# A change to a kernel

A Trainium2 kernel in Tile. Each change is traced through the code before it is run; then its result is given, and at the end why.

## The inputs

From the reference program:

~~~python
D_MODEL = 1024
BATCH = 1
SEQ = 1024
DEPTH = 2
N_REC_LAYERS = (DEPTH + 1) // 2
N_ATT_LAYERS = DEPTH // 2
D_A = D_MODEL // 2
A_HEADS = 4
A_BLOCK = D_A // A_HEADS
CONV_WIDTH = 4
CONV_PAD = (2, 1)
RGLRU_C = 8.0
D_B = D_MODEL // 2
B_HEADS = 4
B_DK = D_B // B_HEADS
B_DV = D_B // B_HEADS
CHUNK = 32
REC_IN = 2 * D_A + 5 * D_B
REC_SPLITS = (D_A, 2 * D_A, 2 * D_A + D_B, 2 * D_A + 2 * D_B, 2 * D_A + 3 * D_B, 2 * D_A + 4 * D_B)
HEAD_DIM = 64
N_Q_HEADS = D_MODEL // HEAD_DIM
N_KV_HEADS = 4
GROUP = N_Q_HEADS // N_KV_HEADS
WINDOW = 128
QBLOCK = 128
ROPE_THETA = 10000.0
QKV_OUT = (N_Q_HEADS + 2 * N_KV_HEADS) * HEAD_DIM
D_FF = 4 * D_MODEL
EPS = 1e-6
kernel_name = "hybrid_rglru_hgrn2_swa_encoder"
_first_inputs = setup_inputs
_narrow_inputs = setup_inputs
~~~

The reference program's inputs, by name, type and shape:

~~~text
x: float32 [1, 1024, 1024]
norm_g: float32 [2, 4, 1024]
rec_w_in: float32 [1, 1024, 3584]
rec_conv_w: float32 [1, 4, 512]
rec_conv_b: float32 [1, 512]
rg_w_r: float32 [1, 2, 4, 128, 128]
rg_b_r: float32 [1, 2, 512]
rg_w_i: float32 [1, 2, 4, 128, 128]
rg_b_i: float32 [1, 2, 512]
rg_lambda: float32 [1, 2, 512]
hgrn_lb_logits: float32 [2, 1, 512]
hgrn_norm_g: float32 [1, 512]
rec_w_out: float32 [1, 1024, 1024]
att_w_qkv: float32 [1, 1024, 1536]
att_sinks: float32 [1, 16]
att_w_o: float32 [1, 1024, 1024]
mlp_w1: float32 [2, 1024, 4096]
mlp_w2: float32 [2, 4096, 1024]
~~~

## The kernel

This version passes the check below. Parts that the changes do not touch are left out, as marked.

~~~python
from contextlib import ExitStack, contextmanager
import concourse.bass as bass
import concourse.tile as tile
from concourse import mybir
from concourse.masks import make_identity
from concourse._compat import with_exitstack
F32 = mybir.dt.float32
F32R = mybir.dt.float32r
BF16 = mybir.dt.bfloat16
U32 = mybir.dt.uint32
AF = mybir.ActivationFunctionType
ALU = mybir.AluOpType
AX = mybir.AxisListType
PSUM = bass.MemoryType.PSUM
DRAM = bass.MemoryType.DRAM
P = 128
D = 1024
S = 1024
KT = D // P
NB = S // P
DFF = 4 * D
EPS = 1e-6
DA = D // 2
DB = D // 2
HEADS = 4
HD = 64
NQ = 16
NKV = 4
GRP = NQ // NKV
TINY = 2.0 ** -60
ATT_ORDER = ("K00 Q010 Q000 K01 Q011 Q001 V00 !U00 !U01 !U02 V01 !U03 Q100 !U06 Q110 !U04 "
# ... lines 32 to 34 left out
REC_ORDER = ("X0 X1 L0 X2 A3 L1 X3 G0 L2 L3 V0 Q1 Q0 Z1 "
             "Z0 S0 z0 s0 z1 !O0 V1 S1 s1 Z3 Q2 G1 !O1 V2 "
             "Z2 G2 S2 z2 s2 !O2 z3 V3 Q3 S3 G3 s3 O3")
TABLES = {
# ... lines 39 to 42 left out
    AF.Ln: "natural_log_exp_and_others",
    AF.Sqrt: "sqrt_and_others",
}
@with_exitstack
def trunk_kernel(ctx, tc, x, norm_g, rec_w_in, rec_conv_w, rec_conv_b, rg_w_r, rg_b_r, rg_w_i,
# ... lines 48 to 50 left out
    V, A, G, T, Y = nc.vector, nc.scalar, nc.gpsimd, nc.tensor, nc.sync
    cst = ctx.enter_context(tc.tile_pool(name="cst", bufs=1))
    xp = ctx.enter_context(tc.tile_pool(name="xp", bufs=8))
    yp = ctx.enter_context(tc.tile_pool(name="yp", bufs=8))
    wp = ctx.enter_context(tc.tile_pool(name="wp", bufs=2))
    dr = ctx.enter_context(tc.tile_pool(name="dr", bufs=1, space=DRAM))
    ident = cst.tile([P, P], F32, name="ident")
    make_identity(nc, ident)
    psum = ctx.enter_context(tc.tile_pool(name="psum", bufs=1, space=PSUM))
    mm_state = {"n": 0, "att": False}
    def mm_ps(tag="mm"):
        if tag == "mm":
            mm_state["n"] += 1
            tag = "m0" if mm_state["att"] else f"m{mm_state['n'] % 2}"
        elif tag == "s":
            tag = "m1"
        return psum.tile([P, 512], F32, tag=tag, name=tag, bufs=4 if tag == "aux" else 2)
    @contextmanager
    def phase(name, **kw):
        with tc.tile_pool(name=name, bufs=1, **kw) as pool:
            mm_state["att"] = name == "att"
            yield pool
    def split(hi, lo, src, eng=None):
        A.activation(hi, src, AF.Copy)
        (eng or V).tensor_tensor(lo, src, hi, op=ALU.subtract)
    def load_split(dram_view, shape, pool, tag, bufs):
        raw = wp.tile(shape, F32, tag="raw", name="raw")
        Y.dma_start(raw, dram_view)
        both = pool.tile(shape[:1] + [2] + shape[1:], F32R, tag=tag, name=tag + "hl", bufs=bufs)
        hi, lo = both[:, 0], both[:, 1]
        split(hi, lo, raw, G if mm_state.get('pool_lo') else None)
        return hi, lo
    ahead = {}
    def load_w1(w, c0):
        if (id(w.tensor), c0, w.offset) in ahead:
            return ahead.pop((id(w.tensor), c0, w.offset))
        return load_split(w[:, c0:c0 + P].rearrange("(k p) c -> p k c", p=P), [P, KT, P], wp, "w1", 3)
    def prefetch(jobs):
        for w, c0 in jobs:
            ahead[id(w.tensor), c0, w.offset] = load_w1(w, c0)
    def proj(xt, w, half, fine=False):
        xh, xl = xt
        wh, wl = w
        o = mm_ps()
        nw = 256 if fine else 512
        for c0 in range(0, 512, nw):
# ... lines 97 to 102 left out
        return o
    def run_slabs(xt, jobs, fine=False):
        for hf in range(2):
            for w, evac in jobs:
                evac(hf, proj(xt, w, hf, fine))
    def rsqrt_mean(pool, ss, n, cnt, tag, act):
        def small(t):
            return pool.tile([P, n], F32, tag=tag + t, name=t, bufs=3)
        ms, y, e, r = (small(t) for t in "myer")
        V.tensor_scalar(ms, ss, 1.0 / cnt, EPS, op0=ALU.mult, op1=ALU.add)
        act(y, ms, AF.Ln)
        act(y, y, AF.Exp, scale=-0.5)
        V.tensor_tensor(e, y, y, op=ALU.mult)
        V.tensor_tensor(e, e, ms, op=ALU.mult)
        V.tensor_scalar(e, e, -0.5, 1.5, op0=ALU.mult, op1=ALU.add)
        V.tensor_tensor(r, y, e, op=ALU.mult)
        return r
    def rsqrt_neg2(pool, src, tag, junk=None):
        def small(t):
            return pool.tile([P, 1], F32, tag=tag + t, name=t, bufs=3)
        if junk is None:
            junk = pool.tile([P, D], BF16, tag="junk", name="junk", bufs=1)
        ss, ms, sq, y, e, r = (small(t) for t in "amsyer")
        A.activation(junk, src, AF.Square, accum_out=ss)
        V.tensor_scalar(ms, ss, 1.0 / D, EPS, op0=ALU.mult, op1=ALU.add)
        mm_state["sqrt"] = A.activation(sq, ms, AF.Sqrt)
        V.reciprocal(y, sq)
        V.scalar_tensor_tensor(e, y, ms[:, 0:1], y, op0=ALU.mult, op1=ALU.mult)
        V.scalar_tensor_tensor(r, e, -3.0, y, op0=ALU.add, op1=ALU.mult)
        return r
    def x_tile(name, dt=F32R):
        return xp.tile([P, 4, 512], dt, tag="x", name=name)
    class Acts:
        def __init__(self, strassen):
            self.strassen = strassen
            self.h, self.l, self.f = ([[None, None], [None, None]] for _ in range(3))
        def __iter__(self):
            return iter((self.h, self.l))
        def blocks(self, sh):
            for i in range(2):
                if not (self.strassen and sh):
                    self.h[i][sh], self.l[i][sh] = x_tile(f"xh{i}{sh}"), x_tile(f"xl{i}{sh}")
                if self.strassen:
                    self.f[i][sh] = x_tile(f"xf{i}{sh}", F32)
    def load_g(pool, layer, j):
        g = pool.tile([P, D], F32, tag="g", name="g", bufs=2)
        Y.dma_start(g, norm_g[layer, j, :].partition_broadcast(P))
        V.tensor_scalar(g, g, -0.5, None, op0=ALU.mult)
        return g
    def normed(pool, hb, g, hg):
        r = rsqrt_neg2(pool, hb, "rp", hg)
        V.scalar_tensor_tensor(hg, hb, r[:, 0:1], g, op0=ALU.mult, op1=ALU.mult)
    def turned(hg, i):
        pt = mm_ps("aux")
        for k in range(4):
            T.transpose(pt[:, k * P:(k + 1) * P], hg[:, (4 * i + k) * P:(4 * i + k + 1) * P], ident)
        return pt.rearrange("p (k c) -> p k c", k=4)
    def block_cols(b):
        return slice((b % 4) * P, (b % 4) * P + P)
    def prep(hg, xt, b):
        sh, blk = b // 4, block_cols(b)
        if b % 4 == 0:
            xt.blocks(sh)
        for i in range(2):
            p4 = turned(hg, i)
            hi, lo = xt.h[i][sh][:, :, blk], xt.l[i][sh][:, :, blk]
            A.activation(hi, p4, AF.Copy)
            V.tensor_tensor(lo, p4, hi, op=ALU.subtract)
            if xt.strassen:
                A.activation(xt.f[i][sh][:, :, blk], p4, AF.Copy)
    def g2_block(b, hids, ws, evac):
        n3 = 3 * len(hids)
        for c in range(2):
            o = mm_ps()
            n = 0
            for (hh, hl), (wh, wl) in zip(hids, ws):
                for p_, q_ in ((hh, wh), (hh, wl), (hl, wh)):
                    T.matmul(o, p_[:, b * P:(b + 1) * P], q_[:, c * 512:(c + 1) * 512],
                             start=(n == 0), stop=(n == n3 - 1))
                    n += 1
            ins = evac(slice(c * 512, (c + 1) * 512), o)
        return ins
    def make_tail(pool, acc, h_src, h_dst, layer, j_post, nxt, nbuf, mb):
        g_post = load_g(pool, layer, j_post)
        state = {}
        if nxt is not None:
            state["g"] = load_g(pool, *nxt)
            state["xt"] = Acts(nxt[1] == 2)
        def add_norm(b, after):
            m = acc[b]
            hb = pool.tile([P, D], F32, tag="hb", name="hb", bufs=nbuf)
            Y.dma_start(hb, h_src[b * P:(b + 1) * P, :])
            mg = pool.tile([P, D], F32, tag="mg", name="mg", bufs=mb)
            G.tensor_tensor(mg, m, g_post, op=ALU.mult)
            r = rsqrt_neg2(pool, m, "rt")
            ins = V.scalar_tensor_tensor(hb, mg, r[:, 0:1], hb, op0=ALU.mult, op1=ALU.add)
            if after is not None and nxt is None:
                tc.add_manual_dep(ins.ins, after.ins.name,
                                  mybir.DependencyInfo(mybir.DependencyClass.NoSync, mybir.DependencyReason.DATA),
                                  reason="evacuate the next block first")
            Y.dma_start(h_dst[b * P:(b + 1) * P, :], hb)
            if nxt is not None:
                normed(pool, hb, state["g"], m)
        def turn(b):
            if nxt is not None:
                prep(acc[b], state["xt"], b)
        return add_norm, turn, state
    def out_proj(ys, w, h_src, h_dst, layer, nxt, pre):
        hid = {}
        def two(k):
            t = xp.tile([P, 2, S], F32R, tag="x", name=f"hx{k}")
            hid[k] = (t[:, 0, :], t[:, 1, :])
            split(*hid[k], ys[k])
        def load_wo(k, pool, tag, bufs):
            return load_split(w[k * P:(k + 1) * P, :], [P, D], pool, tag, bufs)
        def copy(sl, o):
            return A.activation(acc[b][:, sl], o, AF.Copy)
        def add(sl, o):
            return V.tensor_tensor(acc[b][:, sl], o, acc[b][:, sl], op=ALU.add)
        for k in range(4):
            two(k)
        acc = {b: yp.tile([P, D], F32, tag="y", name=f"acc{b}") for b in range(4, NB)}
        ws = [load_wo(k, wp, "w1", 3) for k in range(3)] + [load_wo(3, xp, "x", 8)]
        for b in range(4, NB):
            g2_block(b, [hid[k] for k in range(4)], ws, copy)
        with phase("op") as pool:
            for k in (4, 5):
                two(k)
            for k in (6, 7):
                hid[k] = tuple(pool.tile([P, S], F32R, tag="hid", name=f"hid{v}", bufs=4) for v in "hl")
                split(*hid[k], ys[k])
            ws += [load_wo(k, pool, "wo", 4) for k in range(4, KT)]
            acc.update({b: yp.tile([P, D], F32, tag="y", name=f"acc{b}") for b in range(4)})
            add_norm, turn, st = make_tail(pool, acc, h_src, h_dst, layer, 1, nxt, 3, 2)
            for b in range(NB):
                if b < 4:
                    ins = g2_block(b, [hid[k] for k in range(KT)], ws, copy)
                else:
                    ins = g2_block(b, [hid[k] for k in range(4, KT)], ws[4:], add)
                if b >= 1:
                    add_norm(b - 1, ins)
                if b == 3:
                    prefetch(pre)
                if b == 4:
                    turn(0)
                if 4 <= b < 7:
                    turn(b - 3)
            add_norm(NB - 1, None)
        return st["xt"], acc
    n_pair = DFF // (2 * P)
    chunk_pairs = [range(1, 5), range(5, 8), range(8, 11), range(11, 14)]
    first_pair, last_pairs = 0, (14, 15)
    hid_d = {2 * p + e: dr.tile([P, S], F32, name=f"hid{2 * p + e}") for p in (first_pair, *last_pairs) for e in range(2)}
    hs_d = [{i: dr.tile([len(ps), P, 512], F32, name=f"hs{c}_{i}") for i in range(1, 8)}
            for c, ps in enumerate(chunk_pairs)]
    place = {p: (c, p - ps[0]) for c, ps in enumerate(chunk_pairs) for p in ps}
    def mlp(xt, hgs, layer, h_src, h_dst, nxt, pre):
        w1, w2 = mlp_w1[layer], mlp_w2[layer]
        f32 = lambda t: t.bitcast(F32)
        def strassen_in(pool):
            raws, ops, sums = {}, {}, {}
            def load(p):
                if p < 2:
                    t = pool.tile([P, KT, 2 * P], F32, tag="x" + "hl"[p] + "_7", name="raw2")
                else:
                    t = xp.tile([P, KT, 2 * P], F32, tag="x", name="raw2")
                Y.dma_start(t, w1[:, 2 * p * P:2 * (p + 1) * P].rearrange("(k p) c -> p k c", p=P))
                raws[p] = [t[:, :, 0:P], t[:, :, P:2 * P]]
            def put(p, i, hl):
                ops[p, i] = hl
            def pre_a(p):
                wh, wl = load_w1(w1, 2 * p * P)
                put(p, 1, (wh[:, 0:4], wl[:, 0:4]))
                put(p, 2, (wh[:, 4:8], wl[:, 4:8]))
            def quarters(p):
                r1, r2 = raws[p]
                return r1[:, 0:4], r1[:, 4:8], r2[:, 0:4], r2[:, 4:8]
            def sums1(p):
                a11, a12, a21, a22 = quarters(p)
                t = wp.tile([P, 2, 4, P], F32, tag="raw", name="s12")
                sums[p, 5], sums[p, 6] = t[:, 0], t[:, 1]
                V.tensor_tensor(t[:, 0], a21, a22, op=ALU.add)
                V.tensor_tensor(t[:, 1], t[:, 0], a11, op=ALU.subtract)
            def sums2(p):
                a11, a12, a21, a22 = quarters(p)
                t = wp.tile([P, 4, P], F32, tag="raw", name="s4")
                sums[p, 3] = t
                V.tensor_tensor(t, a12, sums[p, 6], op=ALU.subtract)
                V.tensor_tensor(a21, a11, a21, op=ALU.subtract)
            def lead_sums(p):
                a11, a12, a21, a22 = quarters(p)
                t = wp.tile([P, 4, P], F32, tag="raw", name="s1")
                sums[p, 5], sums[p, 6], sums[p, 3] = t, a11, a12
                V.tensor_tensor(t, a21, a22, op=ALU.add)
                V.tensor_tensor(a21, a11, a21, op=ALU.subtract)
                V.tensor_tensor(a11, t, a11, op=ALU.subtract)
                V.tensor_tensor(a12, a12, a11, op=ALU.subtract)
            def half(p, e, i, j):
                t = wp.tile([P, 2, KT, P], F32R, tag="w1", name="w1hl", bufs=3)
                h, l = t[:, 0], t[:, 1]
                split(h, l, raws[p][e])
                put(p, i, (h[:, 0:4], l[:, 0:4]))
                put(p, j, (h[:, 4:8], l[:, 4:8]))
            def sum_op(p, i):
                t = pool.tile([P, 2, 4, P], F32R, tag="ws", name="ws", bufs=3)
                split(t[:, 0], t[:, 1], sums.pop((p, i)))
                put(p, i, (t[:, 0], t[:, 1]))
# ... lines 310 to 326 left out
            def act_tiles(i):
                acts[i] = tuple(pool.tile([P, 4, 512], F32R, tag=f"x{v}_{i}", name=f"x{v}_{i}") for v in "hl")
            b11, b21 = xt.f[0][0], xt.f[1][0]
            def turn_far(b):
                blk = block_cols(b)
                h3, l3 = (t[:, :, blk] for t in acts[3])
                p4 = turned(hgs[b], 0)
                V.tensor_tensor(t1[:, :, blk], p4, b11[:, :, blk], op=ALU.subtract)
                p4 = turned(hgs[b], 1)
                A.activation(h3, p4, AF.Copy)
                V.tensor_tensor(l3, p4, h3, op=ALU.subtract)
                V.tensor_tensor(t2[:, :, blk], p4, t1[:, :, blk], op=ALU.subtract)
            def product(o, p, i, first, last):
                (ah, al), (bh, bl) = ops.pop((p, i)), acts[i]
                n = 0
                for k in range(4):
                    for a, b in ((ah, bh), (ah, bl), (al, bh)):
                        T.matmul(o, a[:, k, :], b[:, k, :], start=(first and n == 0), stop=(n == 11),
                                 skip_group_check=not first)
                        n += 1
            banks, temps, outs = {}, {}, {}
            half_s = (slice(0, 512), slice(512, 1024))
            def relu2(p, h, s, src):
                c = outs[p][h][:, half_s[s]]
                A.activation(c, c if src is None else src, AF.Relu)
                A.activation(c, c, AF.Square)
            def p1(p):
                banks[p, "a"] = mm_ps("aux")
                product(banks[p, "a"], p, 1, True, False)
                t = temps[p] = yp.tile([P, S], F32, tag="y", name="u")
                A.activation(t[:, half_s[0]], banks[p, "a"], AF.Copy)
            def p2(p):
                product(banks[p, "a"], p, 2, False, True)
                outs[p] = [yp.tile([P, S], F32, tag="y", name="hid0")]
                relu2(p, 0, 0, banks.pop((p, "a")))
            def store(p):
                t = temps[p]
                u2, u3 = t[:, half_s[0]], t[:, half_s[1]]
                c = lambda h, s: outs[p][h][:, half_s[s]]
                if p not in place:
                    for h in (1, 0):
                        Y.dma_start(hid_d[2 * p + h], outs[p][h])
# ... lines 369 to 371 left out
                s1, s2, s4 = u2, u3, yp.tile([P, 512], F32, tag="y", name="s4")
# ... lines 373 to 378 left out
            def side_by_side(p, i):
                t = temps[p]
                u2, u3 = t[:, half_s[0]], t[:, half_s[1]]
                c = lambda h, s: outs[p][h][:, half_s[s]]
                o = banks[p] if i == 4 else mm_ps({3: "m1", 5: "m0", 6: "aux", 7: "m1"}[i])
                banks[p] = o
                product(o, p, i, i != 4, True)
                if i == 3:
                    A.activation(c(0, 1), o, AF.Copy)
                elif i == 5:
                    outs[p].append(yp.tile([P, S], F32, tag="y", name="hid1"))
# ... lines 390 to 403 left out
            def rest(p, slot):
# ... lines 405 to 407 left out
                if slot == 1:
                    banks[p, "b"] = mm_ps("aux")
                    product(banks[p, "b"], p, 6, True, True)
                    V.tensor_tensor(u2, banks.pop((p, "b")), u2, op=ALU.add)
                elif slot == 3:
                    banks[p, "c"] = mm_ps("m0")
                    product(banks[p, "c"], p, 7, True, False)
                    V.tensor_tensor(u3, banks[p, "c"], u2, op=ALU.add)
                elif slot == 4:
                    banks[p, "d"] = mm_ps("m1")
                    product(banks[p, "d"], p, 5, True, False)
                    outs[p].append(yp.tile([P, S], F32, tag="y", name="hid1"))
                    V.tensor_tensor(c(1, 1), banks[p, "d"], u3, op=ALU.add)
                elif slot == 5:
                    product(banks[p, "c"], p, 4, False, True)
                    V.tensor_tensor(c(1, 0), banks.pop((p, "c")), u2, op=ALU.add)
                    relu2(p, 1, 1, None)
                elif slot == 6:
                    product(banks[p, "d"], p, 3, False, True)
                    V.tensor_tensor(c(0, 1), banks.pop((p, "d")), u2, op=ALU.add)
                    relu2(p, 1, 0, None)
# ... lines 429 to 495 left out
        acc = []
        def plain(js, tiles, first, tail, fill):
            add_norm, turn = tail or (None, None)
            hs, ws = [tiles[j][0] for j in js], [tiles[j][1] for j in js]
            def evac(sl, o):
                dst = acc[b][:, sl]
                if first:
                    return A.activation(dst, o, AF.Copy)
                return V.tensor_tensor(dst, o, dst, op=ALU.add)
# ... lines 505 to 515 left out
        def split_in_place(h, l):
            A.activation(h, f32(l), AF.Copy)
            V.tensor_tensor(l, f32(l), h, op=ALU.subtract)
        def plain_hid(j, t):
            h, l = t[:, 0], t[:, 1]
            Y.dma_start(f32(l), hid_d[j])
            return h, l
        def plain_w2(j, t):
            raw = wp.tile([P, D], F32, tag="raw", name="raw")
            Y.dma_start(raw, w2[j * P:(j + 1) * P, :])
            split(t[:, 0], t[:, 1], raw)
            return t[:, 0], t[:, 1]
        def hl_tile(pool, tag, **kw):
            return pool.tile([P, 2, S], F32R, tag=tag, name=tag + "hl", **kw)
        ORDER = (1, 6, 2, 7, 5, 4, 3)
        def strassen_out(pool):
            qt = pool.tile([P, 4, 512], F32, tag="f", name="q", bufs=6)
            seq = [(c, i) for c in range(len(chunk_pairs)) for i in ORDER]
            src, ops = {}, {}
            def tile_n(where, tag, dt, name, n, **kw):
                return where.tile([P, 4, 512], dt, tag=tag, name=name, **kw)[:, 0:n]
            def fetch(k):
                c, i = seq[k]
                ps = chunk_pairs[c]
                n = len(ps)
                l = tile_n(xp, "x", F32R, "hidl", n)
                Y.dma_start(f32(l), hs_d[c][i].rearrange("n p c -> p n c"))
                ops[k] = [l]
                if i == 1:
                    rows = w2[2 * ps[0] * P:2 * (ps[-1] + 1) * P, :].rearrange("(n e p) d -> e p n d", e=2, p=P)
                    for name, e, d in (("11", 0, 0), ("12", 0, 1), ("22", 1, 1), ("21", 1, 0)):
                        t = src[c, name] = tile_n(pool, "f", F32, "b" + name, n, bufs=6)
                        Y.dma_start(t, rows[e][:, :, d * 512:(d + 1) * 512])
            def prep(k):
                c, i = seq[k]
                n = len(chunk_pairs[c])
                b = lambda name: src[c, name]
                if i == 6:
                    t2 = src[c, "t2"] = tile_n(pool, "f", F32, "t2", n, bufs=6)
                    V.tensor_tensor(b("12"), b("12"), b("11"), op=ALU.subtract)
                    V.tensor_tensor(t2, b("22"), b("12"), op=ALU.subtract)
                l = ops[k][0]
                h = tile_n(xp, "x", F32R, "hidh", n)
                split_in_place(h, l)
                wh = tile_n(wp, "w1", F32R, "w2h", n, bufs=3)
                wl = tile_n(xp, "x", F32R, "w2l", n)
                split(wh, wl, b({1: "11", 6: "t2", 2: "21", 7: "11", 5: "12", 4: "21", 3: "22"}[i]))
                ops[k] = (h, l, wh, wl)
                if i == 6:
                    V.tensor_tensor(b("11"), b("t2"), b("11"), op=ALU.subtract)
                if i == 2:
                    V.tensor_tensor(b("21"), b("21"), b("t2"), op=ALU.subtract)
# ... lines 568 to 590 left out
            def finish():
                for m in range(4):
                    q = qt[:, m, :]
                    V.tensor_tensor(acc[m][:, 512:1024], acc[m][:, 512:1024], q, op=ALU.add)
                for m in range(4):
                    t = acc[4 + m].rearrange("p (e c) -> p e c", e=2)
                    q = qt[:, m:m + 1, :].to_broadcast([P, 2, 512])
                    V.tensor_tensor(t, t, q, op=ALU.add)
# ... lines 599 to 601 left out
        with phase("mlp2", reuse_waits="tile") as pool:
# ... lines 603 to 610 left out
            acc += [yp.tile([P, D], F32, tag="y", name=f"acc{b}") for b in range(NB)]
# ... lines 612 to 616 left out
            def last_ops(j):
                hids[j] = plain_hid(j, hl_tile(pool, "f", bufs=6))
                split_in_place(*hids[j])
                i = js.index(j)
                tiles[j] = hids[j], plain_w2(j, hl_tile(wp, "w1", bufs=3) if i < 2 else hl_tile(pool, "f", bufs=6))
# ... lines 622 to 636 left out
    def rec_mix(xt, r):
        w_in = rec_w_in[r]
        ys = [yp.tile([P, S], F32, tag="y", name=f"y{i}") for i in range(KT)]
        with phase("rec") as pool:
            def small(name, n):
                return pool.tile([P, n], F32, name=name)
            def h512(name, bufs=1):
                return pool.tile([P, 512], F32, tag=name, name=name, bufs=bufs)
            def t4(name, bufs=1, shape=(P, S)):
                return pool.tile(list(shape), F32, tag=name, name=name, bufs=bufs)
# ... lines 647 to 700 left out
            for d in range(2):
                m = pool.tile([P, P], F32, name=f"msk{d}")
# ... lines 703 to 708 left out
            for d in range(2):
                for hf in range(2):
                    a_ = pool.tile([P, 4, P], F32, name=f"att{d}{hf}")
# ... lines 712 to 715 left out
            def link(ins):
                if chain:
                    tc.add_manual_dep(ins.ins, chain[-1].ins.name,
                                      mybir.DependencyInfo(mybir.DependencyClass.NoSync, mybir.DependencyReason.DATA),
                                      reason="activation table order")
                chain.append(ins)
            def tab(out_, in_, func, **kw):
                if TABLES[func] != now[0]:
                    now[0] = TABLES[func]
                    link(A.preload_act_table_set(now[0]))
                link(A.activation(out_, in_, func, **kw))
            halves = [slice(0, 512), slice(512, 1024)]
            def rg_lru(hb, xa):
                wg = pool.tile([P, 2, 2, P], F32, tag="wg", name="wg", bufs=1)
# ... lines 730 to 737 left out
                xh, xl = (pool.tile([P, S], F32R, tag=f"st{v}", name=f"xc{v}", bufs=1) for v in range(2))
                V.tensor_copy(xh, xc)
                V.tensor_tensor(xl, xc, xh, op=ALU.subtract)
                gh, gl = (pool.tile([P, 2, 2, P], F32R, tag=t, name=t, bufs=1) for t in ("kd", "kt"))
# ... lines 742 to 745 left out
                for d, hf in order:
                    c = 4 * d + hb
                    pr, pi = mm_ps("aux"), mm_ps("aux")
                    for i, o in enumerate((pr, pi)):
                        for n, (a_, b_) in enumerate(((gh, xh), (gh, xl), (gl, xh))):
                            T.matmul(o, a_[:, i, d, :], b_[:, halves[hf]], start=(n == 0), stop=(n == 2))
                    rts[d, hf], its[d, hf], ths[d, hf] = h512("sp", 4), h512("km", 4), h512("g2", 4)
                    tab(rts[d, hf], pr, AF.Sigmoid, bias=br[:, c:c + 1])
                    tab(its[d, hf], pi, AF.Sigmoid, bias=bi[:, c:c + 1])
                    tab(ths[d, hf], rts[d, hf], AF.Tanh, scale=ncl[:, c:c + 1])
                    G.tensor_tensor(its[d, hf], its[d, hf], xc[:, halves[hf]], op=ALU.mult)
                for d, hf in order:
                    c = 4 * d + hb
                    e2 = h512("e3")
                    tab(rts[d, hf], rts[d, hf], AF.Exp, scale=cl[:, c:c + 1])
                    V.tensor_tensor(e2, rts[d, hf], rts[d, hf], op=ALU.mult)
                    V.scalar_tensor_tensor(ths[d, hf], e2, 1.0, ths[d, hf], op0=ALU.add, op1=ALU.mult)
                hs = [t4("qs0"), t4("qs1")]
                for i, (d, hf) in enumerate(order):
                    th, at, it, h, sl = ths[d, hf], rts[d, hf], its[d, hf], hs[d], halves[hf]
                    tab(th, th, AF.Sqrt)
                    V.tensor_tensor(it, it, th, op=ALU.mult)
                    if d == 0:
                        init = 0.0 if i % 2 == 0 else h[:, 511:512]
                        V.tensor_tensor_scan(h[:, sl], at, it, initial=init, op0=ALU.mult, op1=ALU.add)
                    else:
                        init = 0.0 if i % 2 == 0 else h[:, 512:513]
                        V.tensor_tensor_scan(h[:, sl][:, ::-1], at[:, ::-1], it[:, ::-1], initial=init,
                                             op0=ALU.mult, op1=ALU.add)
                G.tensor_tensor(hs[0], hs[0], hs[1], op=ALU.add)
                V.tensor_tensor(ys[hb], ys[hb], hs[0], op=ALU.mult)
            def hg_f(c, zps):
                sp, km = h512("sp", 4), h512("km", 4)
                tab(sp, zps, AF.Sigmoid)
                V.tensor_scalar(sp, sp, omlb[:, c:c + 1], lb[:, c:c + 1], op0=ALU.mult, op1=ALU.add)
                V.tensor_scalar(km, sp, -1.0, 1.0, op0=ALU.mult, op1=ALU.add)
                g2 = h512("g2", 4)
                V.tensor_scalar(g2, sp, 1.0 / TINY, 1.0, op0=ALU.mult, op1=ALU.min)
                V.tensor_scalar(sp, sp, TINY, None, op0=ALU.max)
                return sp, km, g2
            def hg_cum(d, sp, g2):
                tab(sp, sp, AF.Ln)
                tab(g2, g2, AF.Ln)
                for s in range(8):
                    u = slice(s * 64, s * 64 + 64)
                    a_, b_ = sp[:, u], g2[:, u]
                    if d:
                        a_, b_ = a_[:, ::-1], b_[:, ::-1]
                    V.tensor_tensor_scan(a_, a_, b_, initial=0.0, op0=ALU.add, op1=ALU.add)
            def hg_dir(d, hf, cc, km, g2, q, v_n, qs, s_all):
                f, l = (0, 1) if d == 0 else (1, 0)
                sl = halves[hf]
                last, mid = (63, 31) if d == 0 else (0, 32)
                c3 = cc.rearrange("p (s t) -> p s t", t=64)
                tb = c3[:, :, last:last + 1].to_broadcast([P, 8, 64])
                mb = c3[:, :, mid:mid + 1].to_broadcast([P, 8, 64])
                e1, d1, e3, e4 = cc, g2, h512("e3"), h512("e4")
                V.tensor_tensor(d1.rearrange("p (s t) -> p s t", t=64), tb, c3, op=ALU.subtract)
                V.tensor_tensor(e3.rearrange("p (s t) -> p s t", t=64), c3, mb, op=ALU.subtract)
                tab(e1, cc, AF.Exp)
                tab(d1, d1, AF.Exp)
                tab(e4, e3, AF.Exp, scale=-1.0)
                tab(e3, e3, AF.Exp)
                v4 = lambda t_: t_.rearrange("p (n s t) -> p n s t", s=2, t=64)
                e14, d14, q4, km4 = v4(e1), v4(d1), v4(q[:, sl]), v4(km)
                lk = pool.tile([P, 2, 4, 64], F32, tag="lk", name="lk", bufs=1)
                q64l, k64f = lk[:, 0], lk[:, 1]
                kd = h512("kd")
                qs4, kd4 = v4(qs[:, sl]), v4(kd)
                et = lambda sub: e14[:, :, sub, last:last + 1].to_broadcast([P, 4, 64])
                V.tensor_tensor(qs4[:, :, f, :], q4[:, :, f, :], e14[:, :, f, :], op=ALU.mult)
# ... lines 817 to 820 left out
                V.tensor_tensor(kd4[:, :, f, :], k64f, et(l), op=ALU.mult)
                V.tensor_tensor(e3, e3, q[:, sl], op=ALU.mult)
                V.tensor_tensor(e4, e4, km, op=ALU.mult)
                dec = pool.tile([P, 4], F32, tag="dec", name="dec", bufs=4)
                V.tensor_tensor(dec, e14[:, :, 0, last], e14[:, :, 1, last], op=ALU.mult)
                pa = mm_ps("aux")
                for n in range(4):
                    o = n * P
                    ff = slice(o + 64 * f, o + 64 * f + 64)
                    ll = slice(o + 64 * l, o + 64 * l + 64)
                    fp, lp = slice(64 * f, 64 * f + 64), slice(64 * l, 64 * l + 64)
                    T.matmul(pa[:, ff], e4[:, o:o + P], e3[:, ff], start=True, stop=True)
                    T.matmul(pa[lp, ll], e4[:, ll], e3[:, ll], start=True, stop=True)
                    T.matmul(pa[fp, ll], k64f[:, n, :], q64l[:, n, :], start=True, stop=True)
                at = att_t[d, hf]
                V.copy_predicated(at, msk[d].rearrange("p (o c) -> p o c", o=1).to_broadcast([P, 4, P]),
                                  pa.rearrange("p (n c) -> p n c", n=4))
                pk = mm_ps("aux")
                for n in range(4):
                    T.transpose(pk[:, n * P:(n + 1) * P], kd[:, n * P:(n + 1) * P], ident)
                kt = h512("kt")
                A.activation(kt, pk, AF.Copy)
                pu = mm_ps("aux")
                order = range(4) if d == 0 else range(3, -1, -1)
                for n in order:
                    T.matmul(pu[:, n * P:(n + 1) * P], kt[:, n * P:(n + 1) * P], v_n[:, 4 * hf + n, :],
                             start=True, stop=True)
                for n in order:
                    nb = 4 * hf + n
                    nx = nb + 1 if d == 0 else nb - 1
                    if not 0 <= nx < NB:
                        continue
                    if nb == (0 if d == 0 else NB - 1):
# ... lines 854 to 860 left out
            def do_q(hd):
                q = qs_[hd] = t4("q", 2)
                def evac(hf, o):
                    A.activation(q[:, halves[hf]], o, AF.Copy)
                run_slabs(xt, [(load_w1(w_in, col(0, hd)), evac)])
            def do_v(hd):
                v_n = vs_[hd] = t4("v_n", 1, (P, NB, P))
                def evac(hf, o):
                    vt = h512("vt", 2)
                    A.activation(vt, o, AF.Copy)
                    pv = mm_ps("aux")
                    for n in range(4):
                        T.transpose(pv[:, n * P:(n + 1) * P], vt[:, n * P:(n + 1) * P], ident)
                    A.activation(v_n[:, 4 * hf:4 * hf + 4, :], pv.rearrange("p (n c) -> p n c", n=4), AF.Copy)
                run_slabs(xt, [(load_w1(w_in, col(3, hd)), evac)])
            def stage1(hd, d):
                w = load_w1(w_in, col(1 + d, hd))
                hfs = (0, 1) if d == 0 else (1, 0)
                for hf in hfs:
                    fs[hd, d, hf] = hg_f(4 * d + hd, proj(xt, w, hf))
                for hf in hfs:
                    hg_cum(d, fs[hd, d, hf][0], fs[hd, d, hf][2])
            def stage2(hd, d):
                dirs[hd, d] = t4(f"qs{d}"), t4(f"st{d}", 1, (P, NB, P))
                for hf in ((0, 1) if d == 0 else (1, 0)):
                    hg_dir(d, hf, *fs.pop((hd, d, hf)), qs_[hd], vs_[hd], *dirs[hd, d])
            def o_final(hd):
                y, v_n = ys[HEADS + hd], vs_[hd]
                for hf in range(2):
                    po = mm_ps("aux")
                    both = h512("vt", 2)
                    V.tensor_tensor(both.rearrange("p (n c) -> p n c", n=4), att_t[0, hf], att_t[1, hf], op=ALU.add)
                    for n in range(4):
# ... lines 894 to 896 left out
                        for d in range(2):
                            qs, st = dirs[hd, d]
                            if nb != (0 if d == 0 else NB - 1):
                                terms.append((qs[:, nb * P:(nb + 1) * P], st[:, nb, :]))
                        for i, (a_, b_) in enumerate(terms):
                            T.matmul(o, a_, b_, start=(i == 0), stop=(i == len(terms) - 1))
                    sq = h512("kt")
                    A.activation(sq, po, AF.Square)
                    ss = pool.tile([P, 4], F32, tag="oss", name="oss", bufs=2)
                    V.tensor_reduce(ss, sq.rearrange("p (n c) -> p n c", n=4), op=ALU.add, axis=AX.X)
                    rr = rsqrt_mean(pool, ss, 4, P, "ro", tab)
                    V.tensor_tensor(sq.rearrange("p (n c) -> p n c", n=4), po.rearrange("p (n c) -> p n c", n=4),
                                    rr.rearrange("p (n o) -> p n o", o=1).to_broadcast([P, 4, P]), op=ALU.mult)
                    pt = mm_ps("aux")
                    for n in range(4):
                        T.transpose(pt[:, n * P:(n + 1) * P], sq[:, n * P:(n + 1) * P], ident)
                    yh = y[:, halves[hf]]
                    V.scalar_tensor_tensor(yh, pt, ng[:, hd:hd + 1], yh, op0=ALU.mult, op1=ALU.mult)
            def gate_a(i):
                def evac(hf, o):
                    tab(ys[i][:, halves[hf]], o, AF.Gelu_apprx_tanh)
                return load_w1(w_in, DA + i * P), evac
            def gate_b(hd):
                def evac(hf, o):
                    yh = ys[HEADS + hd][:, halves[hf]]
                    tab(yh, o, AF.Sigmoid)
                    V.tensor_tensor(yh, o, yh, op=ALU.mult)
                run_slabs(xt, [(load_w1(w_in, col(4, hd)), evac)])
            def do_xa(hb):
                xa = t4("q", 2)
                def evac(hf, o):
                    A.activation(xa[:, halves[hf]], o, AF.Copy)
                run_slabs(xt, [(load_w1(w_in, hb * P), evac)])
                return xa
            run_slabs(xt, [gate_a(i) for i in range(3)], True)
            xas = {}
            steps = {
# ... lines 934 to 952 left out
    def attention(xt, a):
        w_qkv = att_w_qkv[a]
        ys = [yp.tile([P, S], F32, tag="y", name=f"y{i}") for i in range(KT)]
        with phase("att") as pool:
            cos, sin = pool.tile([P, S], F32, name="cos"), pool.tile([P, S], F32, name="sin")
            Y.dma_start(cos, cos_t)
            Y.dma_start(sin, sin_t)
            mask = pool.tile([P, 384], BF16, name="mask")
# ... lines 961 to 965 left out
            sink, nsink = pool.tile([P, NQ], F32, name="sink"), pool.tile([P, NQ], F32, name="nsink")
            Y.dma_start(sink, att_sinks[a].partition_broadcast(P))
            V.tensor_scalar(nsink, sink, -1.0, None, op0=ALU.mult)
            def h512(name, bufs=2):
                return pool.tile([P, 512], F32, tag=name, name=name, bufs=bufs)
            def slab(c0, put):
                def evac(hf, o):
                    sl = slice(hf * 512, hf * 512 + 512)
                    qf, rot = h512("qf"), h512("rot", 2)
                    A.activation(qf, o, AF.Copy)
                    for i, j in ((0, 1), (1, 0), (2, 3), (3, 2)):
                        Y.dma_start(rot[32 * i:32 * i + 32, :], qf[32 * j:32 * j + 32, :])
                    V.tensor_tensor(qf, qf, cos[:, sl], op=ALU.mult)
                    G.tensor_tensor(rot, rot, sin[:, sl], op=ALU.mult)
                    (G if mm_state.get('pool_lo') else V).tensor_tensor(qf, qf, rot, op=ALU.add)
                    put(hf, sl, qf)
                return load_w1(w_qkv, c0), evac
            lo64, hi64 = slice(0, 64), slice(64, 128)
            kh, kl, vs = {}, {}, {}
            def put_k(pair):
                def f(hf, sl, r):
                    for e in range(2):
                        g = 2 * pair + e
                        src, oth = (lo64, hi64) if e == 0 else (hi64, lo64)
                        A.activation(kh[g][src, sl], r[src, :], AF.Copy)
                        V.tensor_tensor(kl[g][src, sl], r[src, :], kh[g][src, sl], op=ALU.subtract)
                        Y.dma_start(kl[g][oth, sl].bitcast(F32), kl[g][src, sl].bitcast(F32))
                        Y.dma_start(kh[g][oth, sl].bitcast(F32), kh[g][src, sl].bitcast(F32))
                return f
            def t4r(name, bufs):
                return pool.tile([P, S], F32R, tag=name, name=name, bufs=bufs)
            def put_q(g, e0):
                def f(hf, sl, r):
                    for e in range(2):
                        src, oth = (lo64, hi64) if e == 0 else (hi64, lo64)
                        t = qst[g, hf, e0 + e]
                        A.activation(t[src, :], r[src, :], AF.Copy)
                        (G if g else V).tensor_tensor(t[oth, :], r[src, :], t[src, :], op=ALU.subtract)
                return f
            def do_v(pair):
                for e in range(2):
                    vs[2 * pair + e] = pool.tile([P, NB, P], F32R, tag="vs", name="vs", bufs=2)
                def evac(hf, o):
                    vt = h512("qf")
                    A.activation(vt, o, AF.Copy)
                    pv = mm_ps("aux")
                    for n in range(4):
                        T.transpose(pv[:, n * P:(n + 1) * P], vt[:, n * P:(n + 1) * P], ident)
                    pv4 = pv.rearrange("p (n e c) -> p n e c", n=4, e=2)
                    for e in range(2):
                        t = vs[2 * pair + e][:, 4 * hf:4 * hf + 4, :]
                        A.activation(t[:, :, 0:64], pv4[:, :, e, :], AF.Copy)
                        V.tensor_tensor(t[:, :, 64:128], pv4[:, :, e, :], t[:, :, 0:64], op=ALU.subtract)
                return load_w1(w_qkv, (NQ + NKV) * HD + pair * P), evac
            qst = {}
            def new_qst(g, hf):
                for j in range(GRP):
                    qst[g, hf, j] = pool.tile([P, 512], F32R, tag="qst", name="qst", bufs=8)
            def new_kv(pair):
                for e in range(2):
                    kh[2 * pair + e] = t4r("kh", 2)
                    kl[2 * pair + e] = t4r("kl", 2)
            def k_job(pair):
                return slab(NQ * HD + pair * P, put_k(pair))
            def unit(g, n):
                lo, hi = max(n - 1, 0), min(n + 2, NB)
                nk = hi - lo
                mo = (lo - n + 1) * P
                qo = (n % 4) * P
                nm = pool.tile([P, GRP], F32, tag="nm", name="nm", bufs=2)
                sm = pool.tile([P, GRP, 3 * P + 1], F32, tag="sm", name="sm", bufs=2)
                heads = slice(g * GRP, (g + 1) * GRP)
                G.tensor_copy(sm[:, :, 0:1], nsink[:, heads].rearrange("p (j o) -> p j o", o=1))
                for j in range(GRP):
                    if j % 2 == 0:
                        pair = [mm_ps("s")[:, 0:nk * P] for _ in range(2)]
                        q2 = [qst[g, n // 4, j + e][:, qo:qo + P] for e in range(2)]
                        kv = slice(lo * P, hi * P)
                        for e in range(2):
                            T.matmul(pair[e], q2[e], kh[g][:, kv], start=True, stop=False)
                        for e, rows in enumerate((lo64, hi64)):
                            T.matmul(pair[e], q2[e][rows, :], kl[g][rows, kv], start=False, stop=True)
                    o = pair[j % 2]
                    V.tensor_tensor_reduce(out=sm[:, j, 1:1 + nk * P], in0=o, in1=mask[:, mo:mo + nk * P], scale=-0.125,
                                           scalar=nsink[:, g * GRP + j:g * GRP + j + 1], op0=ALU.add, op1=ALU.min,
                                           accum_out=nm[:, j:j + 1])
                den = pool.tile([P, GRP], F32, tag="den", name="den", bufs=2)
                for j in range(GRP):
                    e_ = sm[:, j, 0:1 + nk * P]
                    A.activation(e_, e_, AF.Exp, scale=-1.0, bias=nm[:, j:j + 1], accum_out=den[:, j:j + 1])
                V.reciprocal(den, den)
                po = mm_ps("aux")
                for kc in range(nk):
                    pt = mm_ps("aux")
                    for j in range(GRP):
                        T.transpose(pt[:, j * P:(j + 1) * P], sm[:, j, 1 + kc * P:1 + (kc + 1) * P], ident)
                    ph = pool.tile([P, 512], F32R, tag="ph", name="ph", bufs=2)
                    pl = pool.tile([P, 512], F32R, tag="pl", name="pl", bufs=2)
                    split(ph, pl, pt)
                    a_ = vs[g][:, lo + kc, :]
                    T.matmul(po, a_, ph, start=(kc == 0), stop=False)
                    T.matmul(po, a_, pl, start=False, stop=(kc == nk - 1))
                rd = mm_ps("aux")
                for j in range(GRP):
                    T.transpose(rd[0:64, j * P:(j + 1) * P], den[:, j:j + 1].to_broadcast([P, 64]), ident)
                ph_ = pool.tile([64, 512], F32, tag="po", name="posb", bufs=1)
                A.activation(ph_, po[64:128, :], AF.Copy)
                V.tensor_tensor(ph_, po[0:64, :], ph_, op=ALU.add)
                for j in range(GRP):
                    dst = ys[2 * g + j // 2][64 * (j % 2):64 * (j % 2) + 64, n * P:(n + 1) * P]
                    V.tensor_tensor(dst, rd[0:64, j * P:(j + 1) * P], ph_[:, j * P:(j + 1) * P], op=ALU.mult)
            jobs, seen = {}, 0
            def start_job(key):
                kind, i = key[0], int(key[1])
                if kind == "K":
                    new_kv(i)
                    return k_job(i)
                if kind == "V":
                    return do_v(i)
                s2 = int(key[2])
                return slab(i * GRP * HD + s2 * P, put_q(i, 2 * s2))
            for st in ATT_ORDER.split():
                if "U" in st:
                    g, n = int(st[-2]), int(st[-1])
                    mm_state["pool_lo"] = True
                    if st[0] == "!":
                        with tc.high_priority():
                            unit(g, n)
# ... lines 1094 to 1096 left out
                key, hf = st[:-1], int(st[-1])
                if key not in jobs:
                    jobs[key] = start_job(key)
                if key[0] == "Q" and (int(key[1]), hf, 0) not in qst:
                    new_qst(int(key[1]), hf)
                w, evac = jobs[key]
                seen += 1
                evac(hf, proj(xt, w, hf, seen <= 6))
            mm_state["pool_lo"] = False
        return ys
    depth = norm_g.shape[0]
    n_sub = 2 * depth
    hd_ = [x[0]] + [dr.tile([S, D], F32, name=f"hres{i}") for i in range(n_sub - 1)] + [out[0]]
    def first_slabs(layer):
        if layer >= depth:
            return []
        if layer % 2 == 0:
            return [(rec_w_in[layer // 2], DA + i * P) for i in range(3)]
        return [(att_w_qkv[layer // 2], c) for c in (NQ * HD, 0, P)]
    with phase("pre") as pool:
        A.preload_act_table(AF.Sqrt)
        xt = Acts(False)
        hbs = []
        def load_x(b):
            hbs.append(pool.tile([P, D], F32, tag="hb", name="hb", bufs=NB))
            Y.dma_start(hbs[b], x[0, b * P:(b + 1) * P, :])
# ... lines 1123 to 1126 left out
        for b in range(NB):
            hg = pool.tile([P, D], F32, tag="hg", name="hg", bufs=4)
            normed(pool, hbs[b], g0, hg)
            prep(hg, xt, b)
            prefetch(todo[b:b + 1])
            if b + 2 < NB:
                load_x(b + 2)
    for layer in range(depth):
# ... lines 1135 to 1141 left out
        xt, hgs = out_proj(ys, w_o, hd_[2 * layer], hd_[2 * layer + 1], layer, (layer, 2),
                           [(mlp_w1[layer], 2 * j * P) for j in range(3)])
        nxt = (layer + 1, 0) if layer + 1 < depth else None
        xt = mlp(xt, hgs, layer, hd_[2 * layer + 1], hd_[2 * layer + 2], nxt, first_slabs(layer + 1))
_INS = ['x', 'norm_g', 'rec_w_in', 'rec_conv_w', 'rec_conv_b', 'rg_w_r', 'rg_b_r', 'rg_w_i', 'rg_b_i',
        'rg_lambda', 'hgrn_lb_logits', 'hgrn_norm_g', 'rec_w_out', 'att_w_qkv', 'att_sinks', 'att_w_o',
        'mlp_w1', 'mlp_w2']
_OUTS = [((1, 1024, 1024), 'float32')]
def _rope_tables(np):
    half = HD // 2
    pos = np.arange(S, dtype=np.float32)
    inv = np.float32(10000.0) ** (-np.arange(0, HD, 2, dtype=np.float32) / np.float32(HD))
    ang = pos[None, :] * inv.astype(np.float32)[:, None]
    c, s = np.cos(ang).astype(np.float32), np.sin(ang).astype(np.float32)
    cos = np.concatenate([c, c, c, c], axis=0)
    sin = np.concatenate([-s, s, -s, s], axis=0)
    return np.ascontiguousarray(cos), np.ascontiguousarray(sin)
def kernel(**inputs):
    import numpy as _np
    import concourse.bacc as _bacc
    import concourse.tile as _tile
    from concourse import mybir as _mybir
    from concourse.bass_utils import run_bass_kernel_spmd as _run
    nc = _bacc.Bacc("TRN2", target_bir_lowering=False, num_devices=1)
    arrays, args = {}, []
    cos, sin = _rope_tables(_np)
    feeds = [(n, _np.ascontiguousarray(inputs[n])) for n in _INS] + [("cos", cos), ("sin", sin)]
    for name, a in feeds:
        arrays[f"in_{name}_dram"] = a
        args.append(nc.dram_tensor(f"in_{name}_dram", a.shape, _mybir.dt.from_np(a.dtype), kind="ExternalInput").ap())
    for i, (shape, dtype) in enumerate(_OUTS):
        dt = _mybir.dt.from_np(_np.dtype(dtype))
        args.append(nc.dram_tensor(f"out_{i}_dram", shape, dt, kind="ExternalOutput").ap())
# ... lines 1175 to 1179 left out
~~~

## The check

Each version is built for the chip and then run in the instruction-level simulator with its race detector on. The run must end, and the outputs must be finite and agree with the reference within bounds. A version can fail by a data race, a semaphore race, a deadlock, NaN or inf, wrong values, a read of memory that it has not written, or a refusal by the build. The simulator fills memory that was never written with NaN and refuses most reads of bytes that still belong to an earlier tile. Tile gives a tile its slot at its first write; tiles of one tag take their slots in the order in which the code first writes them, while other ready work may be reordered; a deadlock over slots is found when the kernel is built.

## Change 1, to the kernel above

~~~diff
--- before.py
+++ after.py
@@ -1041,10 +1041,10 @@
                         pair = [mm_ps("s")[:, 0:nk * P] for _ in range(2)]
                         q2 = [qst[g, n // 4, j + e][:, qo:qo + P] for e in range(2)]
                         kv = slice(lo * P, hi * P)
-                        for e in range(2):
-                            T.matmul(pair[e], q2[e], kh[g][:, kv], start=True, stop=False)
-                        for e, rows in enumerate((lo64, hi64)):
-                            T.matmul(pair[e], q2[e][rows, :], kl[g][rows, kv], start=False, stop=True)
+                        for i, (k_, swap) in enumerate(((kh, 0), (kh, 1), (kl, 0))):
+                            for e in range(2):
+                                rows = (lo64, hi64)[e ^ swap]
+                                T.matmul(pair[e], q2[e][rows, :], k_[g][rows, kv], start=(i == 0), stop=(i == 2))
                     o = pair[j % 2]
                     V.tensor_tensor_reduce(out=sm[:, j, 1:1 + nk * P], in0=o, in1=mask[:, mo:mo + nk * P], scale=-0.125,
                                            scalar=nsink[:, g * GRP + j:g * GRP + j + 1], op0=ALU.add, op1=ALU.min,
~~~

### Trace

1. The diff has one hunk, in `unit(g, n)`.
   - Removed: two matmuls `T.matmul(pair[e], q2[e], kh[g][:, kv], start=True, stop=False)` over 128 rows, and two over 64 rows with `kl`.
   - Added: six matmuls over 64 rows, looping i over (kh,0), (kh,1), (kl,0) and e over 0,1, with `rows = (lo64, hi64)[e ^ swap]`.
   - Touched: the PSUM tiles of tag "m1" behind `pair`, the `qst` tiles, `kh[g]` and `kl[g]`. No tag, shape or pool changes.

2. Is the arithmetic the same?
   - `put_q` writes `t[src, :]` as the rounded q and `t[oth, :]` as the remainder, with src = lo64 for e=0 and hi64 for e=1.
   - `put_k` fills `kh[g]` and `kl[g]` on both halves, the second by DMA from the first.
   - The old 128-row matmul summed q_hi·kh + q_lo·kh. The old 64-row one added q_hi·kl.
   - New, e=0: i=0 lo64 gives q_hi·kh; i=1 hi64 gives q_lo·kh; i=2 lo64 gives q_hi·kl.
   - New, e=1: hi64, lo64, hi64 give the same three terms.
   - The values agree up to fp32 summation order.

3. Were all operand bytes written? Rows lo64 and hi64 of `q2[e]` come from the two statements in `put_q`. Both halves of `kh[g]` come from `A.activation(kh[g][src, sl], ...)` and `Y.dma_start(kh[g][oth, sl]...)`. The old 128-row matmul read all of them, so this is no new read. The `kl` rows are those read before. Closed.

4. Are the shapes legal? Each matmul has K=64, M=128 and N = nk*P: 256 at n=0 and n=7, 384 at n=1 to 6. N stays at most 512, so one 2 KiB bank holds the output. Both operands start at the same partition, 0 or 64. The old `kl` matmuls used such slices too, and the row start positions 0 and 64 are allowed. Closed.

5. Are the accumulation flags right? For each e, `start=(i == 0)` is set on the first matmul into `pair[e]` and `stop=(i == 2)` on the third. `mm_ps("s")` returns two tiles of tag "m1", bufs=2, each [P, 512] F32, which is a full bank. So `pair[0]` and `pair[1]` are different banks, and neither start clears the other's bits. Slot order is unchanged: `pair[0]` is written first, then `pair[1]`. Closed by the shape in `mm_ps`.

6. What orders the writes into one bank? With bank X for `pair[0]` and Y for `pair[1]`, the issue order is:
   - M1: rows 0-63, X
   - M2: rows 64-127, Y
   - M3: rows 64-127, X
   - M4: rows 0-63, Y
   - M5: rows 0-63, X
   - M6: rows 64-127, Y

   M1 and M3 write the same columns and all 128 partitions of X, from disjoint row groups. M2 and M4 do the same in Y, and so do M3/M5 and M4/M6.

7. Did the old code have such a pair? In X it ran a 128-row matmul and then a lo64 one, and the first occupies every row group that the second uses. Y had 128 rows and then hi64. The two 64-row matmuls of different row tiles went to different banks. The removed form therefore never put two disjoint row tiles into one bank; the new form does so in every pair.

8. Does a wait separate M1 and M3? The matmuls are on one engine with no other engine between them, so Tile gives queue order only. The Trainium skill's PSUM page says different row tiles cannot access one bank at the same time, that software must synchronize them, and that two such writes of one tiling mode into one bank and quadrant raise a collision or give silently wrong sums. M2, between them, sits on the other row group from M1 and so does not hold M1 and M3 apart by itself.

9. Could in-order completion close it? The TensorE page of the Trainium skill states that matmuls start and end in program order, and M3 must follow M2 on rows 64-127, while M2 starts only about 4 ns after M1 with equal N. So the real overlap may be small. But ordered ends do not keep two wavefronts from writing the bank together: M3 may stream while M1 drains. The stated rule for row tiles remains without a wait. The suspicion stands.

10. Remaining places: `V.tensor_tensor_reduce` reads `pair[j % 2]` after the last writer, i=2, by Tile's cross-engine dependency. At j=2 the new `pair` takes slots released by those reads. No deadlock arises, since two slots are taken and released as before.

11. Values, flags, slots and operands hold. The fault met first is the unordered accumulation from row tiles 0 and 64 into the same bank, at the first `unit` call. It should be reported as a data race on PSUM. The remaining doubt is whether the detector takes queue order on TensorE as sufficient.

Verdict before the run: it fails with a data race (chance of passing: 27 in 100).

### Result

The version failed with a data race.

~~~text
PsumBankConflict: PSUM bank conflict (core 0): PE WRITE(m1_10133) and the earlier PE WRITE(m1_10133) both use PSUM bank 4, partitions 0-31, and nothing orders them: the earlier instruction is PE instruction #5612 and engine PE is only synchronized with PE instructions through #5596. PSUM collision: two Tensor Engine matmuls from different row tiles (stationary operands at SBUF partitions 0 and 64, tiling mode 64x128) write the same PSUM bank quadrant (partitions 0-127 and 0-127) without ordering. The PE array runs different row tiles of one tiling mode concurrently; on trn2 this is NRT error 1004 (PSUM_COLLISION) at 4 or more fp32 columns per matmul and silently wrong sums at 1-2 columns.
Prior Instruction I-10135 :  PE Matmult wait:S[Activation_49]>=808 out=[dt.float32@m1_10133_set:[[512, 128], [1, 256]]] in=[dt.float32r@kh_9689_set:[[1024, 64], [1, 256]], dt.float32r@qst_9760_set:[[512, 64], [1, 128]]] start_tensor_calc=True stop_tensor_calc=False tile_size=(64, 128) tile_position=(0, 0) 
Current Instruction I-10137 :  PE Matmult wait:S[DVE_49]>=1489 out=[dt.float32@m1_10133_set:[[512, 128], [1, 256]]] in=[dt.float32r@kh_9689_set+65536:[[1024, 64], [1, 256]], dt.float32r@qst_9760_set+32768:[[512, 64], [1, 128]]] start_tensor_calc=False stop_tensor_calc=False tile_size=(64, 128) tile_position=(64, 0) 
~~~

## Trying a fix

Step 6 found this fault: I-10135 is its M1 and I-10137 its M3, row positions 0 and 64, both writing m1_10133 in bank 4. Keeping both heads' rounded values in one `qst` tile and their remainders in the next leaves each bank one row tile.

~~~diff
--- before.py
+++ after.py
@@ -997,9 +997,5 @@
             def put_q(g, e0):
                 def f(hf, sl, r):
-                    for e in range(2):
-                        src, oth = (lo64, hi64) if e == 0 else (hi64, lo64)
-                        t = qst[g, hf, e0 + e]
-                        A.activation(t[src, :], r[src, :], AF.Copy)
-                        (G if g else V).tensor_tensor(t[oth, :], r[src, :], t[src, :], op=ALU.subtract)
+                    split(qst[g, hf, e0], qst[g, hf, e0 + 1], r, G if g else V)
                 return f
             def do_v(pair):
@@ -1042,8 +1038,7 @@
                         q2 = [qst[g, n // 4, j + e][:, qo:qo + P] for e in range(2)]
                         kv = slice(lo * P, hi * P)
-                        for i, (k_, swap) in enumerate(((kh, 0), (kh, 1), (kl, 0))):
-                            for e in range(2):
-                                rows = (lo64, hi64)[e ^ swap]
-                                T.matmul(pair[e], q2[e][rows, :], k_[g][rows, kv], start=(i == 0), stop=(i == 2))
+                        for i, (k_, part) in enumerate(((kh, 0), (kh, 1), (kl, 0))):
+                            for e, rows in enumerate((lo64, hi64)):
+                                T.matmul(pair[e], q2[part][rows, :], k_[g][rows, kv], start=(i == 0), stop=(i == 2))
                     o = pair[j % 2]
                     V.tensor_tensor_reduce(out=sm[:, j, 1:1 + nk * P], in0=o, in1=mask[:, mo:mo + nk * P], scale=-0.125,
~~~

Each unit keeps its 64-row matmuls, three per head: `pair[0]` receives only rows 0-63 and `pair[1]` only rows 64-127, so neither bank mixes row tiles. The three products are the same, and `kh` and `kl` hold both halves. Eight `qst` slots still suffice, first written in the same order. The remaining risk is a changed schedule, since the two tiles of a pair now become ready and free together. Chance of passing: 90 in 100.

The patched version passed the check.

The pass confirms that the check accepts one row tile per bank, with no wait added; the patched version was not run on a chip. The patch cures the fault: `pair[0]` and `pair[1]` still take 64-row matmuls on separate row groups. It gives up the alternation of row groups within one head (`swap`) and the old packing of one head's rounded value and remainder into one `qst` tile. No other printed matmul needs the same repair.

## Why change 1 failed

The deciding rule is on the PSUM page of the Trainium skill: different row tiles of one tiling mode may not write one bank and quadrant at the same time, and software has to order them. Before the change, the `kh` matmul used all 128 rows and the two 64-row `kl` matmuls went to separate banks. A chip would be endangered too: the message gives error 1004 at four or more fp32 columns per matmul, and these matmuls write 256 or 384. This kernel was not run on a chip.

The trace in hindsight. Steps 6 to 8 decided it and hold: they name the pair in X and the missing order. Step 9's remark that "the real overlap may be small" was a doubt left open. The run does not measure overlap on a chip, but it settles the doubt kept in step 11: the detector does not accept TensorE queue order across row tiles of one tiling mode that write the same PSUM bank and quadrant. The M2/M4, M3/M5 and M4/M6 pairs of step 6 break the same rule, though the message names one pair. The patched version has none of them. No deciding step rested on left-out lines.

To carry over. When two matmuls use different row tiles of one tiling mode, as 64-row slices at partitions 0 and 64 do, check whether they write the same PSUM bank and quadrant. Queue order on TensorE does not order such writes, whether or not they accumulate. Give each row tile its own bank, or put a wait on the earlier matmul's completion between them.
